# A change to a kernel

A Trainium2 kernel in raw Bass. Each change is traced through the code before it is run; then its result is given, and at the end why.

## The inputs

From the reference program:

~~~python
D_MODEL = 1024
BATCH = 1
SEQ = 256
DEPTH = 2
GRID_W = 64
NA_HEADS = 8
NA_HEAD_DIM = 64
NA_WIDTH = NA_HEADS * NA_HEAD_DIM
NA_KR_MAX = 8
NA_KW = 16
HY_WIDTH = 512
HY_SHORT = 3
HY_POS_BANDS = 16
HY_POS_DIM = 1 + 2 * HY_POS_BANDS
HY_FFN_HIDDEN = 64
HY_DECAY_TARGET = 1e-2
HY_FAST_PCT = 0.3
HY_SLOW_PCT = 1.5
HY_FILTER_SCALE = 0.03
N_BRANCHES = 2
IN_WIDTH = 3 * NA_WIDTH + 3 * HY_WIDTH + N_BRANCHES * D_MODEL
PEER_HEADS = 8
PEER_NKEYS = 128
PEER_N = PEER_NKEYS * PEER_NKEYS
PEER_DKEY = 256
PEER_TOPK = 16
PEER_CHUNK = 128
EPS = 1e-6
kernel_name = "hybrid_na_hyena_peer_encoder"
_drawn_inputs = setup_inputs
def setup_inputs(seed: int = 0) -> dict:
    key = jax.random.key(seed)
    ks = iter(jax.random.split(key, 32))
    def nrm(shape, scale):
        return jax.random.normal(next(ks), shape, jnp.float32) * scale
    return {
        "x": nrm((BATCH, SEQ, D_MODEL), 1.0),
        "norm1_g": 1.0 + nrm((DEPTH, D_MODEL), 0.02),
        "w_in": nrm((DEPTH, D_MODEL, IN_WIDTH), D_MODEL ** -0.5),
        "gate_b": nrm((DEPTH, N_BRANCHES, D_MODEL), 0.02),
        "na_q_g": 1.0 + nrm((DEPTH, NA_HEAD_DIM), 0.02),
        "na_k_g": 1.0 + nrm((DEPTH, NA_HEAD_DIM), 0.02),
        "na_rpb": nrm((DEPTH, NA_HEADS, 2 * NA_KR_MAX - 1, 2 * NA_KW - 1), 0.02),
        "hy_conv_w": nrm((DEPTH, HY_SHORT, 3 * HY_WIDTH), HY_SHORT ** -0.5),
        "hy_conv_b": nrm((DEPTH, 3 * HY_WIDTH), 0.02),
        "hy_w1": nrm((DEPTH, HY_POS_DIM, HY_FFN_HIDDEN), HY_POS_DIM ** -0.5),
        "hy_b1": nrm((DEPTH, HY_FFN_HIDDEN), 0.02),
        "hy_freq": 1.0 + nrm((DEPTH, HY_FFN_HIDDEN), 0.02),
        "hy_w2": nrm((DEPTH, HY_FFN_HIDDEN, HY_FFN_HIDDEN), HY_FFN_HIDDEN ** -0.5),
        "hy_b2": nrm((DEPTH, HY_FFN_HIDDEN), 0.02),
        "hy_w3": nrm((DEPTH, HY_FFN_HIDDEN, 2 * HY_WIDTH), HY_FILTER_SCALE * HY_FFN_HIDDEN ** -0.5),
        "hy_bias": nrm((DEPTH, HY_WIDTH), 1.0),
        "w_up_na": nrm((DEPTH, NA_WIDTH, D_MODEL), NA_WIDTH ** -0.5),
        "w_up_hy": nrm((DEPTH, HY_WIDTH, D_MODEL), HY_WIDTH ** -0.5),
        "w_out": nrm((DEPTH, D_MODEL, D_MODEL), D_MODEL ** -0.5),
        "norm2_g": 1.0 + nrm((DEPTH, D_MODEL), 0.02),
        "peer_wq": nrm((DEPTH, D_MODEL, PEER_HEADS * PEER_DKEY), D_MODEL ** -0.5),
        "peer_subkeys": nrm((DEPTH, PEER_HEADS, 2, PEER_NKEYS, PEER_DKEY // 2), (PEER_DKEY // 2) ** -0.5),
        "peer_u": nrm((DEPTH, PEER_N, D_MODEL), D_MODEL ** -0.5),
        "peer_v": nrm((DEPTH, PEER_N, D_MODEL), D_MODEL ** -0.5),
    }
def setup_inputs(seed=0):
    import zlib
    import numpy as np
    out = dict(_drawn_inputs(seed))
    spreads = {}
    factors = {'gate_b': 8.0,
     'na_q_g': 8.0,
     'na_k_g': 8.0,
     'na_rpb': 8.0,
     'hy_b1': 8.0,
     'hy_freq': 8.0,
     'hy_b2': 8.0,
     'norm2_g': 8.0,
     'peer_wq': 2.918,
     'peer_subkeys': 2.918,
     'peer_u': 3.248,
     'peer_v': 2.905}
    for name, (base, spread) in spreads.items():
        noise = np.random.default_rng([zlib.crc32(name.encode()), seed]).standard_normal(out[name].shape)
        drawn = base * np.exp(spread * noise) if base else spread * noise
        out[name] = __import__('jax').numpy.asarray(drawn.astype(out[name].dtype))
    for name, factor in factors.items():
        out[name] = (out[name] * factor).astype(out[name].dtype)
    return out
~~~

## The kernel

This version passes the check below. Parts that the changes do not touch are left out, as marked.

~~~python
import math
from contextlib import ExitStack
import numpy as np
import concourse.bass as bass
from concourse import mybir
from concourse.alu_op_type import AluOpType as ALU
P = 128
D = 1024
S = 256
DEPTH = 2
GRID_W = 64
ROWS = S // GRID_W
# ... lines 13 to 21 left out
NK = 128
TOPK = 16
EPS = 1e-6
KT = D // P
TT = S // P
RING = 4
HT = D // 2
T_QK, T_V, T_HY, T_GATE = 0, 8, 12, 24
T_UP, T_OUT, T_WQ, T_U = 40, 48, 56, 72
T_VT = T_U + NK
TILES = T_VT + NK
# ... lines 33 to 70 left out
        self.sem, self.per_layer = sem, per_layer
    def at(self, layer, count):
        return layer * self.per_layer + count
def encoder_kernel(nc, x_in, stream, subkeys, cols, ffn_cols, w1_in, w2_in, w3_in, skip_in, rpb_in,
                   pos_in, dft_in, decay_in, spread_in, mask_in, mats_in, iota_in, out):
    ctx = ExitStack()
    with ctx:
# ... lines 78 to 81 left out
        def sig(name, per_layer):
            return Signal(sem(name), per_layer)
# ... lines 84 to 86 left out
        xT = sb("xT", [P, KT, S])
        act_parts = sb("act_parts", [P, 2, KT, S], F32R)
        act_hi, act_lo = act_parts[:, 0, :, :], act_parts[:, 1, :, :]
        w_hi = sb("w_hi", [P, 2 * AHEAD, HT], F32R)
        w_lo = sb("w_lo", [P, 2 * AHEAD, HT], F32R)
# ... lines 92 to 102 left out
        norm_tmp = sb("norm_tmp", [P, 3, S])
# ... lines 104 to 110 left out
        bank = [ctx.enter_context(nc.psum_tensor(f"bank{i}", [P, 512], F32)) for i in range(8)]
# ... lines 112 to 123 left out
        def rounded(name, kb, n=KT):
            return nc.alloc_sbuf_tensor_at(name, [P, n, S], F32R, offset=arena_at + kb * 1024)
        raw_parts2 = rounded("raw_parts2", 8, 2 * KT)
        raw_hi = [None, rounded("raw_hi1", 49), raw_parts2[:, 0:KT, :]]
# ... lines 128 to 134 stand in the diff
        qk_raw = part(8, 8, S)
        zT = part(8, 4, S)
        qk_sq = part(16, 8, S)
        qk_n = part(24, 8, S)
        v_tok = part(32, TT, HW)
        u_pad = part(36, 12, S + 2)
# ... lines 141 to 227 left out
        hi_ready = sig("hi_ready", 2 * TILES)
        lo_ready = [sig(f"lo_ready{half}", TILES) for half in range(2)]
        tile_done = sig("tile_done", TILES)
# ... lines 231 to 237 left out
        raw_hi_ready = sig("raw_hi_ready", 2 * KT)
        raw_ready = sig("raw_ready", 2 * KT)
        sq_ready = sig("sq_ready", KT // 2 + KT)
        sq_used = sig("sq_used", KT // 2 + KT - 1)
# ... lines 242 to 244 left out
        h_made = sig("h_made", KT)
        h_hi_ready = sig("h_hi_ready", KT)
        h_ready = sig("h_ready", KT)
# ... lines 248 to 254 stand in the diff
        v_ready = sig("v_ready", 2)
        ss_done = sig("ss_done", 1)
        qk_var_ready = sig("qk_var_ready", 1)
# ... lines 258 to 290 left out
        up_used = sig("up_used", 16)
        out_used = sig("out_used", 8)
# ... lines 293 to 320 left out
        def _(sp):
# ... lines 322 to 367 left out
            def load_x(b):
                two = slice(2 * b, 2 * b + 2)
                sp.dma_start(xT[:, two, :], x_in[:, two, :]).then_inc(x_loaded[b], 16)
# ... lines 371 to 391 left out
            def store(n, b, tokens):
                two = slice(2 * b, 2 * b + 2)
                sp.wait_ge(x_summed.sem, x_summed.at(DEPTH - 1, n))
                sp.dma_start(out[:, two, tokens], xT[:, two, tokens]).then_inc(stored, 16)
# ... lines 396 to 401 left out
        def low_parts(eng, l, i, tile, halves=(0, 1)):
            for half in halves:
                eng.wait_ge(hi_ready.sem, hi_ready.at(l, i * (2 * RING) + (2 * tile + half + 1)))
                part_ = 2 * (tile % AHEAD) + half
                eng.tensor_tensor(w_lo[:, part_, :], ring[:, tile % RING, half * HT:(half + 1) * HT],
                                  w_hi[:, part_, :].bitcast(F32), ALU.subtract).then_inc(lo_ready[half].sem, 1)
        @block.gpsimd
        def _(pool):
            def low_half(l, tile, half, nr):
                pool.wait_ge(hi_ready.sem, hi_ready.at(l, nr))
                part_ = 2 * (tile % AHEAD) + half
                pool.tensor_tensor(w_lo[:, part_, :], ring[:, tile % RING, half * HT:(half + 1) * HT],
                                   w_hi[:, part_, :].bitcast(F32), ALU.subtract).then_inc(lo_ready[half].sem, 1)
# ... lines 415 to 452 left out
        def _(act):
            steps = [0]
            def high_wait(l, i, tile):
                slot = ring_full[tile % RING]
                act.wait_ge(slot.sem, slot.at(l, i * 16 + 16 * (tile // RING + 1)))
                if tile >= AHEAD:
                    act.wait_ge(tile_done.sem, tile_done.at(l, i * RING + (tile + 1 - AHEAD)))
            def high_half(tile, half):
                nc.scalar.activation(w_hi[:, 2 * (tile % AHEAD) + half, :],
                                     ring[:, tile % RING, half * HT:(half + 1) * HT], ACT.Copy
                                     ).then_inc(hi_ready.sem, 1)
# ... lines 464 to 468 left out
            def act_layer(l):
# ... lines 470 to 475 left out
                def link(ins):
                    steps[0] += 1
                    ins.then_inc(act_chain, 1)
                    act.wait_ge(act_chain, steps[0])
# ... lines 480 to 483 left out
                def tile_wait(tile):
                    assert n_split[0] == tile + AHEAD
                    split_next()
                def copy_tile(tile, m, dst):
                    tile_wait(tile)
                    nc.scalar.activation(dst, bank[m % 4][:, 0:S], ACT.Copy).then_inc(tile_copied.sem, 1)
                def raw_high(n, k, src):
                    gain = (C_G1, C_G2)[n - 1]
                    nc.scalar.activation(raw_hi[n][:, k, :], src, ACT.Copy,
                                         scale=col[:, gain + k:gain + k + 1]).then_inc(raw_hi_ready.sem, 1)
# ... lines 494 to 504 left out
                def square_pair(b):
# ... lines 506 to 509 left out
                    if b >= 2:
                        act.wait_ge(sq_used.sem, sq_used.at(l, b - 1))
                    nc.scalar.activation(bank[6 + b % 2][:, :], x_pair(b), ACT.Square).then_inc(sq_ready.sem, 1)
                def square_one(m):
                    if m >= 2:
                        act.wait_ge(sq_used.sem, sq_used.at(l, KT // 2 + m - 1))
                    nc.scalar.activation(bank[2 + m % 2][:, 0:S], bank[4 + m % 4][:, 0:S], ACT.Square
                                         ).then_inc(sq_ready.sem, 1)
                def norm_root(n):
# ... lines 519 to 521 left out
                    root(norm_tmp, ms_ps, P, root_ready.sem)
                def norm_high(n, pairs):
                    for b in pairs:
                        act.wait_ge(h_made.sem, h_made.at(l, (n - 1) * (KT // 2) + b + 1))
                        nc.scalar.activation(act_hi[:, 2 * b:2 * b + 2, :].rearrange("p a t -> p (a t)"),
                                             h_ps[b % 2][:, :], ACT.Copy).then_inc(h_hi_ready.sem, 1)
# ... lines 528 to 538 left out
                def second_half(tile):
# ... lines 540 to 542 left out
                    if l:
                        act.wait_ge(tile_done.sem, tile_done.at(l - 1, TILES - AHEAD + tile + 1))
                    high_half(tile, 1)
                def next_halves(tile, between):
# ... lines 547 to 551 left out
                    act.wait_ge(tile_done.sem, tile_done.at(l, tile - 1))
# ... lines 553 to 589 left out
                for m in range(8):
                    if m >= AHEAD:
                        tile_wait(T_QK + m)
# ... lines 593 to 595 left out
                    nc.scalar.activation(qk_sq[:, m, :], bank[m % 4][:, 0:S], ACT.Square
                                         ).then_inc(tile_copied.sem, 1)
                    if 4 <= m <= 6:
                        norm_high(1, ((0,), (1, 2), (3,))[m - 4])
                def hyena_in(n):
                    copy_tile(T_HY + n, 8 + n, u_pad[:, n, 1:S + 1])
# ... lines 602 to 604 left out
                tile_wait(T_V)
                tile_wait(T_V + 1)
# ... lines 607 to 609 left out
                tile_wait(T_V + 2)
                tile_wait(T_V + 3)
                act.wait_ge(v_scale_ready.sem, v_scale_ready.at(l, 1))
                for tt in range(TT):
                    nc.scalar.activation(v_tok[:, tt, :], bank[6 + tt][:, :], ACT.Copy,
                                         scale=v_rms[:, 2, tt:tt + 1]).then_inc(v_ready.sem, 1)
                sine(2, h2)
# ... lines 617 to 623 stand in the diff
                                         ).then_inc(filters_hi_ready.sem, 1)
                for n in range(4, 7):
                    hyena_in(n)
                for ri in range(2):
                    act.wait_ge(spec_done.sem, spec_done.at(l, 2 * ri + 1))
                    nc.scalar.activation(even_part[:, ri, :], bank[4 + 2 * ri][:, :], ACT.Copy
                                         ).then_inc(even_kept.sem, 1)
                for n in range(7, 10):
                    hyena_in(n)
                def gate(m):
                    tile_wait(T_GATE + m)
                    nc.scalar.activation(gates[:, m, :], bank[m % 4][:, 0:S], ACT.Tanh, scale=0.5,
                                         bias=half_gate_b[:, l, m:m + 1]).then_inc(tile_copied.sem, 1)
# ... lines 637 to 656 left out
                for h in range(NH):
                    gate(2 * h)
                    act.wait_ge(pT_done.sem, pT_done.at(l, h + 1))
                    nc.scalar.activation(probs_T[:, h % 2, :, :], bank[6][:, :].rearrange(
                        "p (k q) -> p k q", k=TT), ACT.Copy).then_inc(pT_ready.sem, 1)
# ... lines 662 to 674 left out
                def merged_high(m):
                    act.wait_ge(merged_sum.sem, merged_sum.at(l, m + 1))
                    dst = act_hi[:, m, :] if m < 4 else merged_hi[:, m - 4, :]
                    nc.scalar.activation(dst, bank[m % 4][:, S:2 * S], ACT.Copy).then_inc(merged_hi_ready.sem, 1)
# ... lines 679 to 683 left out
                for n in range(T_UP, T_OUT - 1):
                    tile_wait(n)
# ... lines 686 to 692 left out
                high_wait(l, 0, T_OUT + 1)
# ... lines 694 to 706 left out
                def query_low(w, s, first=False):
                    act.wait_ge(tile_done.sem, tile_done.at(l, w * RING + (T_WQ + s + 1)))
# ... lines 709 to 733 left out
                def first_low(i, n):
                    act.wait_ge(tile_done.sem, tile_done.at(l, i * RING + (T_U + n + 1)))
# ... lines 736 to 747 left out
                def expert_high(i, n):
                    nc.scalar.activation(e_hi[:, n % AHEAD, :], experts[:, bass.ds(i * RING + n, 1), :].rearrange(
                        "p a t -> p (a t)"), ACT.Copy).then_inc(e_hi_ready.sem, 1)
                def late_gelu(i, n, to=fresh):
                    act.wait_ge(tile_done.sem, tile_done.at(l, i * RING + (T_U + ROUTED + n + 1)))
# ... lines 753 to 808 left out
                def v_parts(i, n):
                    act.wait_ge(tile_done.sem, tile_done.at(l, i * RING + (T_VT + n + 1)))
# ... lines 811 to 824 left out
                act.wait_ge(tile_done.sem, tile_done.at(l, last - 1))
                expert_high(0, NK - 1)
                high_half(last, 1)
            def sum_copy(l, half, tt):
                if half and l == DEPTH - 1:
                    act.wait_ge(early_sum.sem, early_sum.at(l, 1))
                elif half:
                    act.wait_ge(tile_done.sem, tile_done.at(l, TILES))
# ... lines 833 to 840 left out
            act.wait_ge(tile_done.sem, tile_done.at(DEPTH - 1, TILES))
# ... lines 842 to 845 left out
        def _(dve):
# ... lines 847 to 850 left out
            def dve_layer(l):
                col = cols_sb[:, min(l, DEPTH - 1), :]
                def link(ins):
                    count[0] += 1
                    ins.then_inc(dve_chain, 1)
                    dve.wait_ge(dve_chain, count[0])
# ... lines 857 to 862 left out
                def raw_low(n, k, src):
                    gain = (C_G1, C_G2)[n - 1]
                    V.scalar_tensor_tensor(raw_lo[n][:, k, :], src, col[:, gain + k:gain + k + 1],
                                           raw_hi[n][:, k, :].bitcast(F32), ALU.mult, ALU.subtract
                                           ).then_inc(raw_ready.sem, 1)
                def add_squares(nr, total, squares):
                    dve.wait_ge(sq_ready.sem, sq_ready.at(l, nr + 1))
                    if nr in (0, KT // 2):
                        ins = V.tensor_copy(total, squares)
                    else:
                        dve.wait_ge(sq_used.sem, sq_used.at(l, nr))
                        ins = V.tensor_tensor(total, total, squares, ALU.add)
                    ins.then_inc(sum_ready.sem if nr == KT // 2 + KT - 1 else sq_used.sem, 1)
# ... lines 876 to 931 left out
                def add_delta(b, dst):
                    dve.wait_ge(delta_done.sem, delta_done.at(l - 1, b + 1))
                    V.tensor_tensor(dst, delta[b][:, :], x_pair(b), ALU.add).then_inc(x_summed.sem, 1)
                def raw_low_pair(b):
                    for j in range(2):
                        dve.wait_ge(raw_hi_ready.sem, raw_hi_ready.at(l, 2 * b + 2 if l else 2 * b + j + 1))
                        src = delta[b][:, j * S:(j + 1) * S] if l else xT[:, 2 * b + j, :]
                        raw_low(1, 2 * b + j, src)
                if l == DEPTH:
# ... lines 941 to 943 left out
                    for tt in range(TT):
                        for b in (2, 3):
# ... lines 946 to 950 left out
                            V.tensor_tensor(dst, last_turned(tt, b), dst, ALU.add).then_inc(x_summed.sem, 1)
# ... lines 952 to 965 left out
                dve.wait_ge(sq_used.sem, sq_used.at(l, KT // 2))
# ... lines 967 to 984 left out
                if l == 0:
# ... lines 986 to 988 left out
                    V.tensor_scalar(half_gate_b[:, :, :], cols_sb[:, :, C_GB:C_GB + 16], 0.5, None, ALU.mult
# ... lines 990 to 993 left out
                link(V.tensor_tensor(rms_ps, ms_ps, norm_tmp[:, 2, :], ALU.mult))
                V.tensor_tensor(rms_ps, rms_ps, norm_tmp[:, 2, :], ALU.mult
# ... lines 996 to 998 left out
                V.tensor_tensor(qk_tmp[:, 2, :], ms_ps, norm_tmp[:, 2, :], ALU.mult
# ... lines 1000 to 1003 left out
                V.tensor_tensor(w3_sd[:, 0, :], w3[:, 0, :], w3[:, 1, :], ALU.add)
                V.tensor_tensor(w3_sd[:, 1, :], w3[:, 0, :], w3[:, 1, :], ALU.subtract
                                ).then_inc(w3_ready.sem, 1)
                for n in range(4):
                    normalise_qk(n)
# ... lines 1009 to 1014 stand in the diff
                    ins = V.tensor_tensor(filters[:, sd, tt, :], bank[4 + n][:, :], decay[:, tt, :], ALU.mult)
                    if n == 0:
                        link(ins)
# ... lines 1018 to 1023 stand in the diff
                                    filters_hi[:, n, :].bitcast(F32), ALU.subtract
                                    ).then_inc(filters_lo_ready.sem, 1)
                dve.wait_ge(tables_in.sem, tables_in.at(l, tables_in.per_layer))
                dve.wait_ge(filters_ready.sem, filters_ready.at(l, 4))
                link(V.tensor_copy(mask_ps, mask))
                for h in range(NH):
                    ins = V.tensor_tensor(bias[:, :, h, :], bias[:, :, h, :],
                                          mask_ps.unsqueeze(1).to_broadcast([P, TT, S]), ALU.add)
                ins.then_inc(bias_ready.sem, 1)
                dve.wait_ge(bias_ready.sem, bias_ready.at(l, 1))
                for ri in range(2):
                    dve.wait_ge(even_kept.sem, even_kept.at(l, ri + 1))
                    dve.wait_ge(spec_done.sem, spec_done.at(l, 2 * ri + 2))
                    even, odd = even_part[:, ri, :], bank[5 + 2 * ri][:, :]
                    V.tensor_tensor(spectrum[:, ri, 0, :], even, odd, ALU.add)
# ... lines 1039 to 1045 stand in the diff
                    link(V.scalar_tensor_tensor(u[:, n, :], u_pad[:, n, 0:S], col[:, w:w + 1], u[:, n, :],
                                                ALU.mult, ALU.add))
                    link(V.scalar_tensor_tensor(u[:, n, :], u_pad[:, n, 2:S + 2], col[:, w + 2:w + 3], u[:, n, :],
                                                ALU.mult, ALU.add))
                def head_scores(h):
                    dve.wait_ge(scores_done.sem, scores_done.at(l, h + 1))
                    link(V.scalar_tensor_tensor(scores[:, h % 2, :, :],
                                                bank[4 + h % 2][:, :].rearrange("p (a t) -> p a t", a=TT),
                                                HD ** -0.5, bias[:, :, h, :], ALU.mult, ALU.add))
                    V.tensor_reduce(soft[:, h % 2, 0, :], scores[:, h % 2, :, :], AX, ALU.max, negate=True
                                    ).then_inc(scores_ready.sem, 1)
                def normalise_probs(h):
                    dve.wait_ge(exp_done.sem, exp_done.at(l, h + 1))
                    link(V.reciprocal(soft[:, h % 2, 2, :], soft[:, h % 2, 1, :]))
                    for qt in range(TT):
                        ins = V.tensor_scalar(probs[:, h % 2, qt, :], probs[:, h % 2, qt, :],
                                              soft[:, h % 2, 2, qt:qt + 1], None, ALU.mult)
# ... lines 1063 to 1124 left out
                def up_product(m):
                    if m % 2:
                        dve.wait_ge(tile_done.sem, tile_done.at(l, T_UP + m // 2 + 1))
                    else:
                        dve.wait_ge(up_half.sem, up_half.at(l, m // 2 + 1))
                def gated_attention(m):
                    up_product(m)
                    V.scalar_tensor_tensor(merged[:, m, :], gates[:, m, :], 1.0, bank[m % 4][:, 0:S],
                                           ALU.add, ALU.mult).then_inc(up_used.sem, 1)
                def gated_sum(m):
# ... lines 1135 to 1138 left out
                    V.tensor_tensor(top, top, merged[:, m, :], ALU.add).then_inc(merged_sum.sem, 1)
                def merged_low(m):
                    dve.wait_ge(merged_hi_ready.sem, merged_hi_ready.at(l, m + 1))
                    hi, lo = (act_hi, act_lo) if m < 4 else (merged_hi, merged_lo)
                    V.tensor_tensor(lo[:, m % 4, :], bank[m % 4][:, S:2 * S], hi[:, m % 4, :].bitcast(F32),
                                    ALU.subtract).then_inc(up_used.sem, 1)
# ... lines 1145 to 1158 left out
                def mixed_rows(ct):
                    dve.wait_ge(conv_done.sem, conv_done.at(l, ct + 1))
                    V.tensor_tensor(turned(ct), turned(ct), by_parity(u[:, ct, :]), ALU.mult
                                    ).then_inc(mixed_made.sem, 1)
                def mixed_low(ct):
                    dve.wait_ge(mixed_hi_ready.sem, mixed_hi_ready.at(l, ct + 1))
                    V.tensor_tensor(by_parity(act_lo[:, 4 + ct, :]), turned(ct),
                                    by_parity(act_hi[:, 4 + ct, :]).bitcast(F32), ALU.subtract
# ... lines 1167 to 1174 left out
                    gated_sum(m + 1)
                    merged_low(m)
                    merged_low(m + 1)
# ... lines 1178 to 1192 stand in the diff
                    q_ps = bank[s % 4][:, 0:S]
                    V.tensor_tensor(q_ps, q_ps, q_lo[:, s % 2, :], ALU.add).then_inc(q_sum.sem, 1)
                def scale_queries(w, s):
                    add_query(w, s)
                    dve.wait_ge(q_sum.sem, q_sum.at(l, w * RING + (s + 1)))
                    V.tensor_tensor(q2T[:, bass.ds(w * RING + s, 1), :].rearrange("p a t -> p (a t)"),
                                    bank[s % 4][:, 0:S], norm_tmp[:, 2, :], ALU.mult).then_inc(q2_ready.sem, 1)
                for s in range(RING):
                    scale_queries(0, s)
                dve.wait_ge(out_used.sem, out_used.at(l, 8))
# ... lines 1203 to 1208 left out
                def sum_first():
# ... lines 1210 to 1213 left out
                    V.tensor_tensor(u_ps, u_ps, first_lo[:, n % RING, :], ALU.add).then_inc(first_sum.sem, 1)
# ... lines 1215 to 1345 left out
                def weight_experts(i, n):
# ... lines 1347 to 1350 left out
                    V.tensor_tensor(w, w, bank[ROUTE_BANKS[n]][:, :].rearrange("p (t j) -> p j t", t=TOK),
                                    ALU.mult).then_inc(g_used.sem, 1)
                def add_parts(i, n):
                    dve.wait_ge(u_lo_ready.sem, u_lo_ready.at(l, i * RING + (n + 1)))
                    u_ps = bank[n % 2][:, 0:S]
                    V.tensor_tensor(u_ps, u_ps, u_lo[:, n % 2, :], ALU.add).then_inc(u_sum.sem, 1)
                def store_late(i, n, source=fresh):
                    dve.wait_ge(gelu_done.sem, gelu_done.at(l, i * RING + (ROUTED + n + 1)))
                    w = experts[:, bass.ds(i * RING + (ROUTED + n), 1), :].rearrange("p a t -> p (a t)")
                    V.tensor_tensor(w, w, source[n % 2], ALU.mult).then_inc(late_stored.sem, 1)
# ... lines 1361 to 1402 left out
        def _(pe):
            T = nc.tensor
            def pe_layer(l):
                def parts_ready(i, tile, half):
                    pe.wait_ge(lo_ready[half].sem, lo_ready[half].at(l, i * RING + (tile + 1)))
                def weights(part_, tile, k):
                    return part_[:, 2 * (tile % AHEAD) + k // 4, (k % 4) * P:(k % 4 + 1) * P]
                def product(out_, tile, j, k, start, stop, parts=(act_hi, act_lo)):
                    hi, lo = parts
                    T.matmul(out_, weights(w_hi, tile, j), hi[:, k, :], start=start, stop=False,
                             skip_group_check=True)
                    T.matmul(out_, weights(w_hi, tile, j), lo[:, k, :], start=False, stop=False,
                             skip_group_check=True)
                    return T.matmul(out_, weights(w_lo, tile, j), hi[:, k, :], start=False, stop=stop,
                                    skip_group_check=True)
                def raw_parts(n):
                    return raw_hi[n], raw_lo[n]
                def contract(out_, i, tile, wait=None, parts=(act_hi, act_lo)):
                    hi, lo = parts
                    for k in range(KT):
                        if k % 4 == 0:
                            pe.wait_ge(hi_ready.sem, hi_ready.at(l, i * (2 * RING) + (2 * tile + k // 4 + 1)))
                        if wait is not None:
# ... lines 1426 to 1429 left out
                    for k in range(KT):
                        if k % 4 == 0:
                            parts_ready(i, tile, k // 4)
                        ins = T.matmul(out_, weights(w_lo, tile, k), hi[:, k, :], start=False, stop=(k == KT - 1),
                                       skip_group_check=True)
                    return ins
                def wide_tile(out_, i, tile, both, wait=None, mirrored=False, grouped=0):
                    def ready(k):
                        if k % 4 == 0:
                            parts_ready(i, tile, k // 4)
                        if wait is not None:
                            wait(k)
                    def high(k):
                        return T.matmul(out_[:, 0:2 * S], weights(w_hi, tile, k), both[:, :, k, :],
                                        start=(k == 0), stop=mirrored and k == KT - 1, skip_group_check=True)
                    def low(k):
                        return T.matmul(out_[:, 0:S], weights(w_lo, tile, k), both[:, 0, k, :],
                                        start=False, stop=not mirrored and k == KT - 1, skip_group_check=True)
# ... lines 1448 to 1450 left out
                    for k in range(grouped):
                        low(k)
                    for k in range(grouped, KT):
                        ready(k)
                        if mirrored and k % 2:
                            low(k)
                            ins = high(k)
                        else:
# ... lines 1459 to 1471 stand in the diff
                    if n == 1:
                        if l:
                            pe.wait_ge(x_kept.sem, x_kept.at(l - 1, 4))
                        for tt in range(TT):
                            T.matmul(v_ms_ps[:, tt:tt + 1], norm_tmp[:, 1, tt * P:(tt + 1) * P],
                                     mean_all[:, 0:1], start=True, stop=True, skip_group_check=True)
                    T.matmul(bank[4][:, 0:S], mean_all, norm_tmp[:, 1, :], start=True, stop=True,
                             skip_group_check=True).then_inc(ms_done.sem, 1)
# ... lines 1480 to 1489 left out
                def first_high_rows(tile, half):
                    ks = range(4 * half, 4 * half + 4)
                    pe.wait_ge(hi_ready.sem, hi_ready.at(l, AHEAD * half + tile + 1))
                    for k in ks:
                        pe.wait_ge(raw_hi_ready.sem, raw_hi_ready.at(l, k + 1))
# ... lines 1495 to 1499 left out
                def first_second_halves():
# ... lines 1501 to 1505 left out
                    for tile in range(AHEAD):
                        pe.wait_ge(hi_ready.sem, hi_ready.at(l, AHEAD + tile + 1))
# ... lines 1508 to 1519 left out
                    for tile in range(AHEAD):
                        for k in ks[2:]:
                            ins = row_parts(tile, w_hi, raw_lo[1], k, raw_ready)
                        ins.then_inc(tile_done.sem, 1)
                def first_low_rows(tile, half):
# ... lines 1525 to 1528 left out
                    ins.then_inc((half_done, tile_done)[half].sem, 1)
# ... lines 1530 to 1559 left out
                for n in range(4):
                    if n == 1:
                        pe.wait_ge(tile_copied.sem, tile_copied.at(l, 8))
# ... lines 1563 to 1569 left out
                    for half in range(2):
                        parts_ready(0, T_V + n, half)
                        k, part_ = 2 * n + half, 2 * (n % AHEAD) + half
                        for tt in range(TT):
                            tokens = slice(tt * P, (tt + 1) * P)
                            T.matmul(bank[6 + tt][:, :], raw_hi[1][:, k, tokens], w_hi[:, part_, :],
                                     start=(k == 0), stop=False)
                            T.matmul(bank[6 + tt][:, :], raw_hi[1][:, k, tokens], w_lo[:, part_, :],
                                     start=False, stop=False)
                            ins = T.matmul(bank[6 + tt][:, :], raw_lo[1][:, k, tokens], w_hi[:, part_, :],
                                           start=False, stop=(k == KT - 1))
                    ins.then_inc(tile_done.sem, 1)
                    if n == 3:
                        pe.wait_ge(arg_ready.sem, arg_ready.at(l, 1))
                        pe.wait_ge(sin_done.sem, sin_done.at(l, 1))
                        for e in range(TT):
# ... lines 1586 to 1600 stand in the diff
                for n in range(4):
                    sd, e = n // TT, n % TT
                    rows = slice(e * FFN, (e + 1) * FFN)
                    T.matmul(bank[4 + n][:, :], h2[rows, :], w3_sd[rows, sd, :], start=True, stop=True
                             ).then_inc(taps_done.sem, 1)
                for n in range(4, 7):
                    project(T_HY + n, 8 + n)
# ... lines 1608 to 1647 left out
                for h in range(NH):
# ... lines 1649 to 1661 left out
                    project(T_GATE + 2 * h + 1, 20 + 2 * h + 1)
# ... lines 1663 to 1675 left out
                                           probs_T[:, j, kt, :], start=(kt == 0), stop=(kt == TT - 1))
                    ins.then_inc(pv_done.sem, 1)
                def up(n, wait=None):
# ... lines 1679 to 1685 stand in the diff
                        for k in range(4):
                            if wait is not None:
                                wait(k)
                            first, parts = (0, (attn_hi, attn_lo)) if n < 4 else (4, (act_hi, act_lo))
                            ins = product(bank[m % 4][:, 0:S], T_UP + n, 4 * j + k, first + k, k == 0, k == 3,
                                          parts)
                        ins.then_inc((up_half, tile_done)[j].sem, 1)
# ... lines 1693 to 1706 left out
                for j in (0, 1):
                    pe.wait_ge(up_used.sem, up_used.at(l, 8 + j - 3))
                    parts_ready(0, T_UP + 4, j)
                for k in range(4):
                    pe.wait_ge(hyena_ready.sem, hyena_ready.at(l, k + 1))
                    for j in (0, 1):
                        ins = product(bank[(8 + j) % 4][:, 0:S], T_UP + 4, 4 * j + k, 4 + k, k == 0, k == 3)
                        if k == 3:
# ... lines 1715 to 1749 stand in the diff
                        mean_square(2)
                    wide_tile(bank[s % 4], 0, T_WQ + s, both_raw, trunk_part(2) if s == 0 else None)
                with pe.Fori(1, (T_U - T_WQ) // RING) as w:
# ... lines 1753 to 1782 left out
                def v_tile(i, n):
# ... lines 1784 to 1791 left out
                    ins.then_inc(tile_done.sem, 1)
# ... lines 1793 to 1830 left out
            def v_half(n, half, first, last):
                part_ = 2 * (n % AHEAD) + half
                for tt in range(TT):
                    tokens = slice(tt * P, (tt + 1) * P)
                    for w_, e_ in ((w_hi, e_hi), (w_lo, e_hi), (w_hi, e_lo)):
                        ins = T.matmul(bank[4 + 2 * half + tt][:, :], e_[:, n % AHEAD, tokens], w_[:, part_, :],
                                       start=first and w_ is w_hi and e_ is e_hi, stop=last and e_ is e_lo,
                                       skip_group_check=True)
# ... lines 1839 to 1841 left out
            def last_first_half(l):
                part_, slot = 2 * ((NK - 1) % AHEAD), (NK - 1) % AHEAD
# ... lines 1844 to 1852 left out
            def v_last(l, n, half):
# ... lines 1854 to 1858 left out
                if half:
                    ins.then_inc(tile_done.sem, 1)
# ... lines 1861 to 1976 left out
~~~

## The check

Each version is built for the chip and then run in the instruction-level simulator with its race detector on. The run must end, and the outputs must be finite and agree with the reference within bounds. A version can fail by a data race, a semaphore race, a deadlock, NaN or inf, wrong values, a read of memory that it has not written, or a refusal by the build. The simulator fills memory that was never written with NaN and refuses most reads of bytes that still belong to an earlier tile.

## Change 1, to the kernel above

~~~diff
--- before.py
+++ after.py
@@ -128,7 +128,8 @@
         raw_lo = [None, rounded("raw_lo1", 24), raw_parts2[:, KT:2 * KT, :]]
         both_raw = raw_parts2[:, :, :].rearrange("p (b k) t -> p b k t", b=2)
         both_acts = act_parts[:, :, :, :]
-        merged_hi, merged_lo = rounded("merged_hi", 36, 4), rounded("merged_lo", 40, 4)
+        both_merged = rounded("both_merged", 36, 8)[:, :, :].rearrange("p (b k) t -> p b k t", b=2)
+        merged_hi, merged_lo = both_merged[:, 0, :, :], both_merged[:, 1, :, :]
         attn_hi, attn_lo = rounded("attn_hi", 16, 4), rounded("attn_lo", 20, 4)
         spectrum = part(0, 2, TT, HW)
         merged = part(24, KT, S)
@@ -248,7 +249,9 @@
         ffn_done = sig("ffn_done", 2)
         arg_ready = sig("arg_ready", 2)
         sin_done = sig("sin_done", 2)
-        tile_copied = sig("tile_copied", 36)
+        tile_copied = sig("tile_copied", 32)
+        hyena_low = sig("hyena_low", 4)
+        hyena_sum = sig("hyena_sum", 4)
         q_lo_ready = sig("q_lo_ready", 2 * PH)
         q_sum = sig("q_sum", 2 * PH)
         q2_ready = sig("q2_ready", 2 * PH)
@@ -617,7 +620,9 @@
                 act.wait_ge(table_in.sem, table_in.at(l, table_in.per_layer))
                 nc.scalar.activation(dft_hi, dft[:, 0:2, :, :], ACT.Copy).then_inc(dft_hi_ready.sem, 1)
                 for n in range(4):
-                    hyena_in(n)
+                    tile_wait(T_HY + n)
+                    nc.scalar.activation(u_pad[:, n, 1:S + 1], bank[n][:, S:2 * S], ACT.Copy
+                                         ).then_inc(hyena_low.sem, 1)
                 for n in range(4):
                     act.wait_ge(filters_ready.sem, filters_ready.at(l, n + 1))
                     nc.scalar.activation(filters_hi[:, n, :], filters[:, n // TT, n % TT, :], ACT.Copy
@@ -1009,6 +1014,13 @@
                 dve.wait_ge(dft_hi_ready.sem, dft_hi_ready.at(l, 1))
                 V.tensor_tensor(dft_lo, dft[:, 0:2, :, :], dft_hi.bitcast(F32), ALU.subtract
                                 ).then_inc(dft_lo_ready.sem, 1)
+                def add_hyena(n):
+                    dve.wait_ge(hyena_low.sem, hyena_low.at(l, n + 1))
+                    V.tensor_tensor(u_pad[:, n, 1:S + 1], u_pad[:, n, 1:S + 1], bank[n][:, 0:S], ALU.add
+                                    ).then_inc(hyena_sum.sem, 1)
+                add_hyena(0)
+                add_hyena(1)
+                add_hyena(2)
                 for n in range(4):
                     sd, tt = n // TT, n % TT
                     dve.wait_ge(taps_done.sem, taps_done.at(l, n + 1))
@@ -1018,6 +1030,7 @@
                         ins = V.tensor_tensor(filters[0:1, 0, 0, :], filters[0:1, 0, 0, :],
                                               skip[0:1, :], ALU.add)
                     ins.then_inc(filters_ready.sem, 1)
+                add_hyena(3)
                 for n in range(4):
                     dve.wait_ge(filters_hi_ready.sem, filters_hi_ready.at(l, n + 1))
                     V.tensor_tensor(filters_lo[:, n, :], filters[:, n // TT, n % TT, :],
@@ -1039,7 +1052,10 @@
                     first, second = (odd, even) if ri else (even, odd)
                     V.tensor_tensor(spectrum[:, ri, 1, :], first, second, ALU.subtract).then_inc(spec_ready.sem, 1)
                 def conv(n):
-                    dve.wait_ge(tile_copied.sem, tile_copied.at(l, 8 + n + 1))
+                    if n < 4:
+                        dve.wait_ge(hyena_sum.sem, hyena_sum.at(l, n + 1))
+                    else:
+                        dve.wait_ge(tile_copied.sem, tile_copied.at(l, 4 + n + 1))
                     w = C_CW + 3 * n
                     link(V.tensor_scalar(u[:, n, :], u_pad[:, n, 1:S + 1], col[:, w + 1:w + 2],
                                          col[:, C_CB + n:C_CB + n + 1], ALU.mult, ALU.add))
@@ -1178,15 +1194,20 @@
                 for m in (6, 7):
                     gated_sum(m)
                     merged_low(m)
+                def out_squares(m):
+                    add_squares(KT // 2 + m, norm_tmp[:, 1, :], bank[2 + m % 2][:, 0:S])
                 for m in range(8):
                     dve.wait_ge(tile_done.sem, tile_done.at(l, T_OUT + m + 1))
-                    mid = bank[4 + m % 4][:, 0:S]
+                    mid, low = bank[4 + m % 4][:, 0:S], bank[4 + m % 4][:, S:2 * S]
+                    link(V.scalar_tensor_tensor(xT[:, m, :], low, 0.5, xT[:, m, :], ALU.mult, ALU.add))
                     V.scalar_tensor_tensor(mid, mid, 0.5, xT[:, m, :], ALU.mult, ALU.add
                                            ).then_inc(out_sum.sem, 1)
-                    dve.wait_ge(sq_ready.sem, sq_ready.at(l, KT // 2 + m + 1))
+                    if m:
+                        out_squares(m - 1)
+                    dve.wait_ge(raw_hi_ready.sem, raw_hi_ready.at(l, KT + m + 1))
                     raw_low(2, m, mid)
                     V.tensor_copy(xT[:, m, :], mid).then_inc(out_used.sem, 1)
-                    add_squares(KT // 2 + m, norm_tmp[:, 1, :], bank[2 + m % 2][:, 0:S])
+                out_squares(KT - 1)
                 inverse_rms(2)
                 def add_query(w, s):
                     dve.wait_ge(q_lo_ready.sem, q_lo_ready.at(l, w * RING + (s + 1)))
@@ -1459,13 +1480,29 @@
                             high(k)
                             ins = low(k)
                     ins.then_inc(tile_done.sem, 1)
+                def both_halves(tile, m, used):
+                    if used is not None:
+                        pe.wait_ge(tile_copied.sem, tile_copied.at(l, used))
+                    for k in range(KT):
+                        if k % 4 == 0:
+                            pe.wait_ge(hi_ready.sem, hi_ready.at(l, 2 * tile + k // 4 + 1))
+                        T.matmul(bank[m % 4][:, 0:2 * S], weights(w_hi, tile, k), both_acts[:, :, k, :],
+                                 start=(k == 0), stop=False, skip_group_check=True)
+                    for k in range(KT):
+                        if k % 4 == 0:
+                            parts_ready(0, tile, k // 4)
+                        ins = T.matmul(bank[m % 4][:, 0:S], weights(w_lo, tile, k), both_acts[:, 0, k, :],
+                                       start=False, stop=(k == KT - 1), skip_group_check=True)
+                    ins.then_inc(tile_done.sem, 1)
                 def trunk_part(n):
                     def wait(k):
                         pe.wait_ge(raw_ready.sem, raw_ready.at(l, (n - 1) * KT + k + 1))
                     return wait
                 def project(tile, m, wait=None, parts=(act_hi, act_lo)):
-                    if m >= 4:
-                        pe.wait_ge(tile_copied.sem, tile_copied.at(l, m - 3))
+                    if 12 <= m < 16:
+                        pe.wait_ge(hyena_sum.sem, hyena_sum.at(l, m - 11))
+                    elif m >= 4:
+                        pe.wait_ge(tile_copied.sem, tile_copied.at(l, m - 3 if m < 12 else m - 7))
                     contract(bank[m % 4][:, 0:S], 0, tile, wait=wait, parts=parts).then_inc(tile_done.sem, 1)
                 def mean_square(n):
                     pe.wait_ge(sum_ready.sem, sum_ready.at(l, n))
@@ -1586,15 +1623,15 @@
                             rows = slice(e * FFN, (e + 1) * FFN)
                             ins = T.matmul(bank[5][rows, 0:P], w2[rows, :], h1[rows, :], start=True, stop=True)
                         ins.then_inc(ffn_done.sem, 1)
-                project(T_HY, 8)
-                project(T_HY + 1, 9)
+                both_halves(T_HY, 8, 5)
+                both_halves(T_HY + 1, 9, 6)
                 pe.wait_ge(qk_scale_ready.sem, qk_scale_ready.at(l, 1))
                 pe.wait_ge(arg_ready.sem, arg_ready.at(l, 2))
                 pe.wait_ge(v_ready.sem, v_ready.at(l, 2))
                 pe.wait_ge(taps_in.sem, taps_in.at(l, taps_in.per_layer))
                 spread_scales()
-                project(T_HY + 2, 10)
-                project(T_HY + 3, 11)
+                both_halves(T_HY + 2, 10, 7)
+                both_halves(T_HY + 3, 11, 8)
                 pe.wait_ge(sin_done.sem, sin_done.at(l, 2))
                 pe.wait_ge(w3_ready.sem, w3_ready.at(l, 1))
                 pe.wait_ge(qk_ready.sem, qk_ready.at(l, 4))
@@ -1679,7 +1716,7 @@
                     for j in (0, 1):
                         m = 2 * n + j
                         if m < 4:
-                            pe.wait_ge(tile_copied.sem, tile_copied.at(l, 36))
+                            pe.wait_ge(tile_copied.sem, tile_copied.at(l, 32))
                         else:
                             pe.wait_ge(up_used.sem, up_used.at(l, m - 3))
                         parts_ready(0, T_UP + n, j)
@@ -1715,35 +1752,34 @@
                             ins.then_inc((up_half, tile_done)[j].sem, 1)
                 for n in range(5, 8):
                     up(n)
-                def out_product(m, k):
+                def out_rows(k):
+                    return both_acts[:, :, k, :] if k < 4 else both_merged[:, :, k - 4, :]
+                def out_high(m, k):
+                    if k % 4 == 0:
+                        pe.wait_ge(hi_ready.sem, hi_ready.at(l, 2 * (T_OUT + m) + k // 4 + 1))
+                    T.matmul(bank[4 + m % 4][:, 0:2 * S], weights(w_hi, T_OUT + m, k), out_rows(k),
+                             start=(k == 0), stop=False, skip_group_check=True)
+                def out_low(m, k):
                     if k % 4 == 0:
                         parts_ready(0, T_OUT + m, k // 4)
-                    if m == 0:
-                        pe.wait_ge(up_used.sem, up_used.at(l, 8 + k + 1))
-                    return product(bank[4 + m % 4][:, 0:S], T_OUT + m, k, k % 4, k == 0, k == KT - 1,
-                                   (act_hi, act_lo) if k < 4 else (merged_hi, merged_lo))
-                def second_out_high(k):
-                    if k == 0:
-                        pe.wait_ge(hi_ready.sem, hi_ready.at(l, 2 * (T_OUT + 1) + 1))
-                    for moving in (act_hi, act_lo):
-                        T.matmul(bank[5][:, 0:S], weights(w_hi, T_OUT + 1, k), moving[:, k, :],
-                                 start=(k == 0 and moving is act_hi), stop=False, skip_group_check=True)
-                def second_out_low(k):
-                    if k == 0:
-                        parts_ready(0, T_OUT + 1, 0)
-                    T.matmul(bank[5][:, 0:S], weights(w_lo, T_OUT + 1, k), act_hi[:, k, :], start=False, stop=False,
-                             skip_group_check=True)
-                for m in range(8):
+                    return T.matmul(bank[4 + m % 4][:, 0:S], weights(w_lo, T_OUT + m, k), out_rows(k)[:, 0, :],
+                                    start=False, stop=(k == KT - 1), skip_group_check=True)
+                for k in range(KT):
+                    pe.wait_ge(up_used.sem, up_used.at(l, 8 + k + 1))
+                    if k == KT - 1:
+                        out_high(1, 0)
+                        out_high(1, 1)
+                    out_high(0, k)
+                    ins = out_low(0, k)
+                ins.then_inc(tile_done.sem, 1)
+                for m in range(1, 8):
                     if m >= 4:
                         pe.wait_ge(out_used.sem, out_used.at(l, m - 3))
-                    if m == 1:
-                        second_out_low(0)
-                        second_out_low(1)
+                        pe.wait_ge(sq_used.sem, sq_used.at(l, KT // 2 + m - 3))
                     for k in range(2 if m == 1 else 0, KT):
-                        if m == 0 and k == KT - 1:
-                            second_out_high(0)
-                            second_out_high(1)
-                        ins = out_product(m, k)
+                        out_high(m, k)
+                    for k in range(KT):
+                        ins = out_low(m, k)
                     ins.then_inc(tile_done.sem, 1)
                 for s in range(RING):
                     if s == 1:
~~~

### Trace

1. The diff, hunk by hunk.
 - `both_merged` is one F32R buffer at arena kb 36, 8 rows; `merged_hi` and `merged_lo` become views.
 - `tile_copied` 36 → 32 per layer; new `hyena_low` and `hyena_sum`, 4 each.
 - ACT: hyena tiles 0..3 copy `bank[n][:, S:2*S]` to `u_pad`.
 - DVE: `add_hyena(n)` adds `bank[n][:, 0:S]` into `u_pad`.
 - DVE `conv`: new wait counts.
 - DVE out loop: `low` folded into `xT`; `out_squares` moved one trip later; the `sq_ready` wait replaced by a `raw_hi_ready` wait.
 - PE: `both_halves`, banks 0..3, all 512 columns; `project` counts changed; four calls replaced.
 - PE `up`: 36 → 32.
 - PE out product: `out_high` and `out_low` on banks 4..7, 512 columns, with an extra `sq_used` wait.

2. `both_merged`: 8 × 256 × 4 bytes = 8 KiB, kb 36..44. The old pair covered 36..40 and 40..44, so the bytes are the same. Rearranged as `(b k)` with b=2, rows 0..3 are hi and 4..7 lo. `merged_low` still writes `lo[:, m % 4, :]`. Closed.

3. Counts of `tile_copied`: 8 (qk) + 8 (hyena 4..11) + 16 (gates) = 32. `conv(4)` waits 4+4+1 = 9, the first hyena copy after the eight qk. `project` m=16 waits 9, the copy of m=12 in bank 0. m=20 waits 13, hyena n=8, which is m=16. m=35 waits 28, which is m=31. `up` for m<4 waits 32. The printed counts agree.

4. `both_halves(T_HY, 8, 5)`: bank 0 was last read for m=4, fifth in `tile_copied`; 6, 7, 8 serve banks 1..3. High products go to 512 columns with `start=(k == 0)`, and low products add to 0:S. One start clears the bank once; the stop on 0:S alone is also what unmirrored `wide_tile` does. Sum: w_hi·hi + w_lo·hi in the first half and w_hi·lo in the second, the same three products as `contract`.
 Could columns S:2S of banks 0..3 hold something alive? `spread_scales` stands after waits on `arg_ready` and `v_ready`, which free banks 5, 6 and 7. The lines of its body are left out; no printed line puts a live value in that half of banks 0..3 at this stage.

5. `u_pad`: ACT's `tile_wait(T_HY + n)` leads through the split to `tile_done.at(l, ... tile + 1)`, so bank n is complete. ACT writes, `hyena_low` rises, DVE waits `hyena_low.at(l, n + 1)`, then reads SBUF plus one PSUM operand, which is legal on VectorE. ACT and DVE read bank n in turn. PE reuses it at m=12..15 after `hyena_sum` 1..4. `conv(n<4)` waits the same counts.

6. Deadlock around `add_hyena`? DVE waits for hyena 0..2 before the filters loop. PE needs `qk_scale_ready`, `arg_ready` 2, `v_ready` 2 and `taps_in` before tile 2; the printed DVE normalisation comes before `add_hyena`. ACT makes its four copies before its first `filters_ready` wait, so `hyena_low` 4 needs no filter. `add_hyena(3)` after the loop blocks only m=15. No cycle.

7. Out product on PE, m=0: for k=0..7 it waits `up_used` 9..16, one `merged_low` each. `out_rows(k)` takes `both_acts` rows 0..3 and `both_merged` rows 0..3, where `merged_high` and `merged_low` put them. Before k=7, `out_high(1, 0)` and `(1, 1)` start bank 5; m=1 continues at k=2 without a second start, then all eight lows. Only k=0 has start. m=7 waits `hi_ready` 2·(T_OUT+7)+1 and +2, the indices the low-part makers use. Closed.

8. Arithmetic on DVE: `xT += 0.5*low` under `link`, then `mid = 0.5*mid + xT`. This is half of all three products plus the trunk. Each instruction has one PSUM input. Closed.

9. Reuse of banks 4..7: PE m=4 waits `out_used` 1 and `sq_used` 4+1 = 5. nr=4 (square 0) makes `sq_used` 5, so ACT's square of bank 4 has been read out. m=7 waits 8, which is nr=7, square 3. `out_squares(3)` stands in DVE trip 4, which needs only PE tile 4. `square_one(2)` waits `sq_used` 5, from DVE trip 1, before that trip's `raw_hi_ready` wait. No cycle. The final `out_squares(7)` raises `sum_ready`, which `mean_square(2)` waits for at s=1, before s=2 overwrites bank 2.

10. The removed wait `sq_ready.at(l, KT // 2 + m + 1)` did at least two jobs. It covered `raw_hi`, now waited for by name. It also placed DVE's `raw_low(2, m, mid)` and `tensor_copy(xT, mid)` after ACT's `square_one(m)`, which reads `bank[4 + m % 4][:, 0:S]`. Does another line keep those apart now?

11. ACT's order in the out loop is left out, but the old DVE code fixes it: `raw_low` has no wait in its body and read `raw_hi[2]` after only the `sq_ready` wait, so `raw_high` had to come before `square_one` for that wait to cover it. The diff does not touch that ACT loop.

12. Trip m=0: DVE writes `mid` in bank 4, `out_sum` rises, ACT runs `raw_high` and `raw_hi_ready` reaches KT+1. DVE then reads bank 4 in `raw_low`, while ACT goes on to `square_one(0)` reading the same bank, columns and partitions. m=0 has no `sq_used` wait. Trip 3: `square_one(3)` waits `sq_used` 6, met by `out_squares(1)` in DVE trip 2, so it is free too. Trip 7 has the same shape on bank 7. The `sq_ready` wait for square m now comes in trip m+1, after both reads of `mid`. Nothing orders the two engines here.

13. Both accesses are reads, so no value depends on their order. Is that harmless? The Trainium skill's page on PSUM says that two engines in one bank and quadrant at once raise a collision, ScalarE read with VectorE read included, and colliding readers can get wrong data. The kernel's own `raw_low_pair` respects this: for a later layer it waits `2 * b + 2`, both highs of the pair, though the first low needs only the first high; the source there is the shared `delta[b]`. So the suspicion stands. Whether the simulator's detector counts two reads is not shown by a printed line.

14. Ranking: the hyena split, counts, waits and out sums close. The one open fault is the unordered pair on `bank[4 + m % 4]`: ACT `square_one(m)` against DVE `raw_low` and `tensor_copy`, first met at m=0 of layer 0. The forecast is a PSUM bank conflict, with the doubt that a check blind to read pairs would let the version through.

Verdict before the run: it fails with a data race (chance of passing: 40 in 100).

### Result

The version failed with a data race.

~~~text
PsumBankConflict: PSUM bank conflict (core 0): DVE READ(bank4) and the earlier Activation READ(bank4) both use PSUM bank 4, partitions 0-31, and nothing orders them: the earlier instruction is Activation instruction #221 and engine DVE is only synchronized with Activation instructions through #220.
Prior Instruction I-1122 : ACT Activation out=[dt.float32@bank2_set:[[512, 128], [1, 256]]] in=[dt.float32@bank4_set:[[512, 128], [1, 256]], 0, 1, 0] func=ActivationFunctionType.Square  update:S[sq_ready]++1
Current Instruction I-3419 : DVE TensorScalarPtr wait:S[raw_hi_ready]>=9 out=[dt.float32r@raw_parts2_50_set+2048:[[4096, 128], [1, 256]]] in=[dt.float32@bank4_set:[[512, 128], [1, 256]], dt.float32@cols_sb_set+8:[[164, 128], [1, 1]], dt.float32@raw_parts2_50_set:[[4096, 128], [1, 256]]] op0=AluOpType.mult reverse0=False op1=AluOpType.subtract reverse1=False apply_transpose=False is_tensor_scalar_addr=False is_scalar_tensor_tensor=True is_tensor_tensor_scan=False negate_second_output=False  update:S[raw_ready]++1
~~~

## Trying a fix

Steps 10 to 13 found it: #221 is ACT's `square_one(0)` reading `bank4`; DVE's `raw_low(2, 0, mid)` waits only for `raw_hi_ready` 9, which reaches #220. Each trip needs its own square's `sq_ready` before DVE reads `mid` again; `out_squares` can stay one trip later.

~~~diff
--- before.py
+++ after.py
@@ -1206,4 +1206,5 @@
                         out_squares(m - 1)
                     dve.wait_ge(raw_hi_ready.sem, raw_hi_ready.at(l, KT + m + 1))
+                    dve.wait_ge(sq_ready.sem, sq_ready.at(l, KT // 2 + m + 1))
                     raw_low(2, m, mid)
                     V.tensor_copy(xT[:, m, :], mid).then_inc(out_used.sem, 1)
~~~

Square m now completes before `raw_low` and `tensor_copy` read its bank, in all eight trips. From m=2 on, `square_one(m)` needs the `sq_used` count that `out_squares(m - 2)` raises in trip m-1, so the new wait closes no cycle. No count changes. What remains is a hidden fault in later stages or in values, such as a left-out use of the upper bank halves; that is less likely than a pass. Chance of passing: 85 in 100.

The patched version passed the check.

The simulator found no conflict and no wrong value in the patched version, which was not run on a chip. The patch cures the fault: each square is complete before `raw_low` and `tensor_copy` read its bank. It gives up only the overlap of those reads with the square; `out_squares` stays one trip later. The argument that the new wait closes no cycle rests in part on ACT's out loop, whose lines are left out; the run ended, which agrees with it. Change 1 is the version with the `raw_hi_ready` wait alone, and it failed. By step 11's inference the new `sq_ready` wait covers that wait too; no run shown has the deferred `out_squares` and the `sq_ready` wait without it.

## Why change 1 failed

The rule that decides the case is that two engines need an order on one PSUM bank and quadrant even when both only read. The message applies it, and the Trainium skill's page on PSUM states it: colliding readers mostly get wrong data. Before the change, the `sq_ready` wait in front of `raw_low` protected these lines. A chip would be harmed wherever the two reads overlap (not run).

The trace in hindsight. The forecast was right. Steps 10 to 12 decided it. Step 12's "now comes in trip m+1" is wrong for m=7 alone: no trip 8 exists, and that wait stands in `out_squares(KT - 1)` after the loop. Step 11 inferred the left-out ACT order; the message's two instruction counts agree with it. Step 13's appeal to `raw_low_pair` rested on a guess that `delta[b]` is a PSUM bank, since its definition is left out. That step's doubt about read against read is settled: the checker counts it. Step 6's "blocks only m=15" is too narrow: `conv(3)` also waits for `hyena_sum` 4, and the `filters_lo` loop stands behind `add_hyena(3)` in DVE's order; its finding of no cycle does not depend on this. The patched version leaves the hyena split as the change made it and passes, which supports steps 3 to 6 for the simulator.

To carry over. When a wait is replaced by an earlier signal of the same engine, list every later instruction of that engine that the old wait also covered; on one PSUM bank and quadrant, a ScalarE read and a VectorE read need an order too.
